# A change to a kernel

A Trainium2 kernel in raw Bass. Each change is traced through the code before it is run; then its result is given, and at the end why.

## The inputs

From the reference program:

~~~python
D_MODEL = 1024
BATCH = 1
SEQ = 512
DEPTH = 2
N_A = DEPTH // 2
N_B = DEPTH - N_A
N_HEADS = 16
HEAD_DIM = D_MODEL // N_HEADS
CONV_W = 31
FFN_DIM = 2816
FFN_CONV_W = 3
PLE_DIM = 256
Q_BLOCK = 128
LN_EPS = 1e-5
DN_ALPHA = (2.0 * DEPTH) ** 0.25
DN_BETA = (8.0 * DEPTH) ** -0.25
DEPTH_2 = 1
HEAD_DIM_2 = 64
ROPE_DIM = HEAD_DIM_2 // 4
ROPE_THETA = 500000.0
DIFF_HEADS = 4
DIFF_V_DIM = 2 * HEAD_DIM_2
NSA_HEADS = 8
NSA_KV_HEADS = 2
NSA_GROUP = NSA_HEADS // NSA_KV_HEADS
N_BRANCH = 3
CMP_BLOCK = 32
CMP_STRIDE = 16
CMP_HIDDEN = 4 * HEAD_DIM_2
SEL_BLOCK = 64
SEL_TOP_N = 16
WINDOW = 512
D_FF = 2816
SEL_Q_CHUNK = 64
MIX_WIDTH = DIFF_HEADS * DIFF_V_DIM + NSA_HEADS * HEAD_DIM_2
IN_SIZES = (DIFF_HEADS * 2 * HEAD_DIM_2, DIFF_HEADS * 2 * HEAD_DIM_2, DIFF_HEADS * DIFF_V_DIM,
            NSA_HEADS * HEAD_DIM_2) + (NSA_KV_HEADS * HEAD_DIM_2,) * 6 + (NSA_HEADS * N_BRANCH,)
IN_WIDTH = sum(IN_SIZES)
EPS = 1e-6
NEG_INF = -1e30
FORCE_SCORE = 1e9
def setup_inputs(seed=0):
    out = dict(first_inputs(seed))
    for name, value in second_inputs(seed + 1).items():
        if name != "x":
            out[name + "_2"] = value
    return out
def setup_inputs(seed=0):
    import zlib
    import numpy as np
    out = dict(_drawn_inputs(seed))
    spreads = {}
    factors = {'a_pw1_b': 4.302,
     'a_ln_g': 4.801,
     'a_ln_b': 4.452,
     'ffn_conv_b': 6.452,
     'lambda_k2_2': 40.875,
     'cmp_pe_k_2': 25.554,
     'a_pw2_b': 3.458}
    for name, (base, spread) in spreads.items():
        noise = np.random.default_rng([zlib.crc32(name.encode()), seed]).standard_normal(out[name].shape)
        drawn = base * np.exp(spread * noise) if base else spread * noise
        out[name] = jnp.asarray(drawn.astype(out[name].dtype))
    for name, factor in factors.items():
        out[name] = (out[name] * factor).astype(out[name].dtype)
    return out
~~~

## The kernel

This version passes the check below. Parts that the changes do not touch are left out, as marked.

~~~python
from contextlib import ExitStack
import concourse.bass as bass
from concourse import mybir
F32 = mybir.dt.float32
F32R = mybir.dt.float32r
BF16 = mybir.dt.bfloat16
ACT = mybir.ActivationFunctionType
ALU = mybir.AluOpType
AX_X = mybir.AxisListType.X
P = 128
S = 512
D = 1024
KT = D // P
# ... lines 14 to 19 left out
QT = S // P
DH = 64
# ... lines 22 to 25 left out
SLOTS = 4
LEAD = SLOTS - 1
CMP_BLOCK = 32
CMP_STRIDE = 16
NC = S // CMP_STRIDE - 1
CMP_HID = 256
PAIRS = CMP_BLOCK // 2
NSA_HEADS = 8
DIFF_HEADS = 4
COUNTS = [("pw1", 2 * KT), ("pw2", KT)]
for _l in range(2):
    if _l == 1:
        COUNTS += [("qkv", 3 * KT), ("wo", KT)]
# ... lines 39 to 46 stand in the diff
    CHUNK[_n] = NCHUNKS
    NCHUNKS += _k
PARAMS = [("pw1_ba", KT), ("pw1_bg", KT), ("dw_w", KT * CONV_W), ("dw_b", KT), ("aln_g", KT), ("aln_b", KT),
          ("pw2_b", KT), ("mix_g0", KT), ("mix_b0", KT), ("mix_g1", KT), ("mix_b1", KT),
          ("fcw0", FT * FCONV_W), ("fcb0", FT), ("fcw1", FT * FCONV_W), ("fcb1", FT),
          ("ffn_g0", KT), ("ffn_b0", KT), ("ffn_g1", KT), ("ffn_b1", KT),
          ("ff1_pre", KT), ("ff1_post", KT), ("mix_pre", KT), ("mix_post", KT), ("ff2_pre", KT), ("ff2_post", KT),
          ("subln", 1), ("pe_k", PAIRS), ("pe_v", PAIRS), ("w2_k", 2 * DH), ("w2_v", 2 * DH),
# ... lines 55 to 60 left out
CONSTS = [("ident", P), ("mean", P), ("negtri", P), ("negone", P), ("perm", P), ("swap", P), ("maskS", P), ("maskC", P),
# ... lines 62 to 67 left out
TILE_W = [512, 384, 256, 128]
TILE_BANK = [0, 1, 2, 1]
# ... lines 70 to 73 left out
ITEMS = [("copy", "kc", 0), ("copy", "vc", 0), ("rope", "ks", 0), ("turn", "vs", 0), ("rope", "kw", 0),
# ... lines 75 to 79 left out
ROPES = [i for i, it in enumerate(ITEMS) if it[0] == "rope"]
# ... lines 81 to 94 left out
PAIRED = 3
LAMBDA_INIT = 0.2
def build_block(nc, ws, xT, pT, params, consts, rope, w1, out):
    with ExitStack() as ctx:
        def sb(name, shape, dt=F32):
            return ctx.enter_context(nc.sbuf_tensor(name, shape, dt))
        def sem(name):
            return ctx.enter_context(nc.semaphore(name))
# ... lines 103 to 110 left out
        x_squares, = overlay([("x_squares", [P, KT, S], F32)])
        xL = sb("xL", [P, KT, S], F32R)
        tmp = sb("tmp", [P, 10, S])
# ... lines 114 to 131 left out
        _, pf, pH, pL = overlay([("pgap", [P, 18944], F32), ("pf", [P, 2, S], F32), ("pH", [P, 2, S], F32R),
# ... lines 133 to 149 left out
        ps = [banks[:, i, :] for i in range(8)]
        def pc(name, n=0, w=1):
            return par[:, bass.ds(PCOL[name] + n, w)]
        def cc(name, w=P):
            return con[:, CCOL[name]:CCOL[name] + w]
# ... lines 155 to 157 left out
        raw_loaded = [sem(f"raw_loaded{j}") for j in range(SLOTS)]
        high_ready = sem("high_ready")
        low_ready = sem("low_ready")
        chunk_done = sem("chunk_done")
# ... lines 162 to 168 left out
        centered = sem("centered")
        squared = sem("squared")
        sumsq = sem("sumsq")
# ... lines 172 to 180 left out
        conv_done = sem("conv_done")
        conv_free = sem("conv_free")
        c_ready = sem("c_ready")
        res_scaled = sem("res_scaled")
        p_loaded = sem("p_loaded")
        p_high = sem("p_high")
        p_ready = sem("p_ready")
# ... lines 188 to 193 stand in the diff
        gate_act = sem("gate_act")
        h_made = sem("h_made")
        h_high = sem("h_high")
        h_ready = sem("h_ready")
        q_free = sem("q_free")
        qkv_copied = sem("qkv_copied")
        z_ready = sem("z_ready")
# ... lines 201 to 262 left out
        def _(sp_e):
# ... lines 264 to 270 left out
            for c in range(2, SLOTS):
                sp_e.dma_start(raw[:, c, :], ws[c]).then_inc(raw_loaded[c], 16)
            def load(t, j):
                c = t * SLOTS + j
                sp_e.wait_ge(chunk_done, c - SLOTS + 1)
                sp_e.dma_start(raw[:, j, :], ws[bass.ds(c, 1)].rearrange("o p n -> (o p) n"))\
                    .then_inc(raw_loaded[j], 16)
            with sp_e.Fori(1, NCHUNKS // SLOTS) as t:
                for j in range(SLOTS):
                    load(t, j)
            for j in range(NCHUNKS % SLOTS):
                load(NCHUNKS // SLOTS, j)
            for n in range(KT):
# ... lines 284 to 304 stand in the diff
        LNORM = ["conf", "mix0", "ffn0", "mix1", "ffn1"]
        FULL = {n: i for i, n in enumerate(["pw2", "down0", "wo", "down1", "down2", "wout", "down3"])}
        XV = {n: i for i, n in enumerate(["in", "mix0", "ffn0", "mix1", "ff1_pre", "mix_pre", "mixer",
                                          "ff2_pre"])}
        XH = {n: i for i, n in enumerate(["in", "mix0", "ffn0", "mix1", "ff1_pre", "mix_pre", "mixer", "ff2_pre"])}
        NUNITS = DIFF_HEADS + NSA_HEADS
        SRC = {n: i for i, n in enumerate(["conf", "mix0", "ffn0", "mix1", "ffn1", "ff1_post", "mix_post",
                                           "ff2_post"])}
        @block.tensor
        def _(pe):
            def three(bank, w, rh, rl, start, stop, c=None):
                slot, cols = w
                pe.matmul(bank, wH[:, slot, cols], rh, start=start, stop=False)
                pe.matmul(bank, wH[:, slot, cols], rl, start=False, stop=False)
                return pe.matmul(bank, wL[:, slot, cols], rh, start=False, stop=stop)
            def tile_product(bank, c, slot, rH=xH, rL=xL):
                pe.wait_ge(low_ready, c + 1)
                for k in range(KT):
                    mm = three(bank, (slot, slice(k * P, k * P + P)), rH[:, k, :], rL[:, k, :],
                               k == 0, k == KT - 1)
                mm.then_inc(chunk_done, 1)
            def first_pair(b0, b1, c, xname, norm=None):
                pe.wait_ge(low_ready, c + 2)
                for k in range(KT):
                    pe.wait_ge(x_ready, 8 * XV[xname] + k + 1)
                    cols = slice(k * P, k * P + P)
                    for i, b in enumerate((b0, b1)):
                        mm = three(b, ((c + i) % SLOTS, cols), xH[:, k, :], xL[:, k, :], k == 0, k == KT - 1)
                        if k == KT - 1:
                            mm.then_inc(chunk_done, 1)
                    if norm:
                        one_square(norm, k, 5)
            def full_product(name, nk, rH, rL, ready, ready_base, banks_free):
                c0 = CHUNK[name]
                def one_k(k, j, first=False, last=False):
                    pe.wait_ge(low_ready, c0 + k + 1)
# ... lines 341 to 344 left out
                    for n in range(8):
                        if first:
                            banks_free(n)
                        mm = three(ps[n][:], (slot, slice(n * P, n * P + P)), rh, rl, first, last)
                        if last and n < 7:
                            mm.then_inc(bank_done, 1)
                    mm.then_inc(chunk_done, 1)
                before = 1 + (nk - 2) % SLOTS
# ... lines 353 to 360 left out
            def mean_product(name, src):
                i = SRC[name]
                if src is xf:
                    for m in range(PAIRED):
                        pe.wait_ge(paired, PAIRED * (i - 1) + m + 1)
                        pe.matmul(ps[0][:], cc("mean"), tmp[:, m, :], start=m == 0, stop=False)
                    for n in range(2 * PAIRED, KT):
                        pe.wait_ge(src_ready, 8 * i + n + 1)
                        mm = pe.matmul(ps[0][:], cc("mean"), src[:, n, :], start=False, stop=n == KT - 1)
                    mm.then_inc(mean_ready, 1)
                    return
                for n in range(KT):
                    pe.wait_ge(src_ready, 8 * i + n + 1)
                    mm = pe.matmul(ps[0][:], cc("mean"), src[:, n, :], start=n == 0, stop=n == KT - 1)
                mm.then_inc(mean_ready, 1)
# ... lines 376 to 378 left out
            def one_square(name, n, bank):
                pe.wait_ge(squared, 8 * NORM[name] + n + 1)
                pe.matmul(ps[bank][:], cc("mean"), sq[n % 2], start=n == 0, stop=n == KT - 1).then_inc(sumsq, 1)
            def post_sumsq(name):
                squares = squares_of(name)
                pe.wait_ge(src_ready, 8 * SRC[name] + 2)
                for m in range(PAIRED):
                    pe.wait_ge(paired, PAIRED * (SRC[name] - 1) + m + 1)
                    pe.matmul(ps[1][:], cc("mean"), squares[:, 2 * m, :], start=m == 0, stop=False)
                for n in range(2 * PAIRED, KT):
                    pe.wait_ge(squared, 8 * NORM[name] + n + 1)
                    mm = pe.matmul(ps[1][:], cc("mean"), squares[:, n, :], start=False, stop=n == KT - 1)
                mm.then_inc(sumsq, 8)
                if name != "ff2_post":
                    keep_warm(7, 26)
            def sumsq_product(name, bank):
                for n in range(KT):
                    one_square(name, n, bank)
                keep_warm(7, 18)
            def ffn(inst, xname, ple_tiles=0):
                c0 = CHUNK[f"gateup{inst}"]
                def gate_and_up(f, j, c):
                    pe.wait_ge(h_made, f + (24 * inst + 1))
                    tile_product(ps[2 * j][:], c, (c0 + 2 * j) % SLOTS)
                    tile_product(ps[2 * j + 1][:], c + 1, (c0 + 2 * j + 1) % SLOTS)
                if ple_tiles:
                    pe.wait_ge(h_made, 24 * inst + 1)
# ... lines 406 to 412 stand in the diff
                        gate_and_up(t * 2 + j, j, t * 4 + (c0 + 2 * j))
                def banks_free(n):
# ... lines 415 to 440 stand in the diff
                tile_product(ps[2 * j + 1][:], n * 2 + 1, 2 * j + 1)
            def conv_taps(n, j):
                pe.wait_ge(glu_banks_free, n + 3)
                pe.wait_ge(diag_ready, n * PE_TAPS + PE_TAPS)
                pe.wait_ge(conv_free, n + 1)
                for tap in range(PE_TAPS):
                    mm = pe.matmul(ps[4 + j][:], diag[:, j, tap, :], gpad[:, j, tap:tap + S], start=tap == 0,
                                   stop=tap == PE_TAPS - 1)
                mm.then_inc(conv_done, 1)
            pe.sem_inc(conv_done, 2)
            first_pair(ps[0][:], ps[1][:], 0, "in")
            with pe.Fori(0, KT // 2 - 1) as t:
                glu_products(t * 2 + 1, 1)
                conv_taps(t * 2, 0)
                glu_products(t * 2 + 2, 0)
                conv_taps(t * 2 + 1, 1)
            glu_products(KT - 1, 1)
            conv_taps(KT - 2, 0)
            conv_taps(KT - 1, 1)
            mean_product("conf", tmp)
# ... lines 461 to 467 stand in the diff
            sumsq_product("ffn0", 1)
            c0 = CHUNK["qkv"]
            def project(p, j, which):
                if which != 1 and p:
                    pe.wait_ge(q_free, p * 4 + (which + 1))
                elif p > 1:
                    pe.wait_ge(m_ready, p - 1)
                bank = 5 if p == 0 else 7 - which % 2
                tile_product(ps[bank][:], p * 3 + (c0 + which), (c0 + 3 * p + which) % SLOTS)
            def turn_values(p, j):
                pe.wait_ge(qkv_copied, p * 4 + 3)
                for kt in range(QT):
                    mm = pe.transpose(ps[7][:, kt * P:kt * P + P], vT[:, kt * P:kt * P + P], cc("ident"))
                mm.then_inc(vt_ready, 1)
            def scores(p, j):
# ... lines 483 to 488 left out
                for kt in range(QT):
                    for h in range(2):
                        r = slice(DH * h, DH * h + DH)
                        o = TILE_COL[kt]
                        mm = pe.matmul(ps[3 * h + TILE_BANK[kt]][:, o:o + TILE_W[kt]], kT[r, j, kt * P:kt * P + P],
                                       qT[r, j, kt * P:S], start=False, stop=False, skip_group_check=True)
                        if kt == QT - 1:
                            mm.then_inc(z_ready, 1)
# ... lines 497 to 539 left out
            first_pair(ps[7][:], ps[6][:], c0, "ffn0")
            project(0, 0, 2)
            turn_values(0, 0)
            for p in range(KT):
                pair(p, p % 2, p < KT - 1, first=p == 0)
            pe.wait_ge(a_ready, 6 * KT)
            pe.wait_ge(qkv_copied, 4 * KT)
            def wo_free(n):
                if n == 6:
# ... lines 549 to 555 stand in the diff
            sumsq_product("ffn1", 1)
            ffn(2, "ff1_pre")
            post_sumsq("ff1_post")
            c0 = CHUNK["hybrid"]
            def project_item(i):
                b = item_bank(i)
                if bank_before(i):
                    pe.wait_ge(item_read[b], bank_before(i))
                tile_product(ps[b], c0 + i, (c0 + i) % SLOTS)
            def second_step(i):
                b = item_bank(i)
                pe.wait_ge(item_read[b], TAKEN[i])
                if ITEMS[i][0] == "rope":
                    mm = pe.matmul(ps[b], cc("perm"), pre[:, ROPES.index(i) % 2, :], start=True, stop=True)
                else:
                    for t in range(QT):
                        mm = pe.transpose(ps[b][:, t * P:t * P + P], vturn0[:, t * P:t * P + P], cc("ident"))
                mm.then_inc(second_done, 1)
            def hidden_layer():
                pe.wait_ge(blocks_ready, 2)
                pe.wait_ge(w1_loaded, 32)
                for pair_ in range(PAIRS):
                    for kv, blk in ((0, blk_k), (1, blk_v)):
                        mm = pe.matmul(ps[1][DH * kv:DH * kv + 2 * NC, 0:CMP_HID],
# ... lines 580 to 582 left out
                        if pair_ == PAIRS - 1:
                            mm.then_inc(hid_psum, 1)
            def turn_hidden():
                pe.wait_ge(hid_ready, 2)
                for kv in range(2):
                    r = slice(DH * kv, DH * kv + 2 * NC)
                    for m in range(2):
                        mm = pe.transpose(ps[(2, 5)[kv]][:, m * 2 * NC:(m + 1) * 2 * NC], hid[r, m * P:(m + 1) * P],
                                          con[r, CCOL["ident"] + DH * kv:CCOL["ident"] + DH * kv + 2 * NC])
                    mm.then_inc(hid_psum, 1)
            def second_layer():
# ... lines 594 to 598 left out
                for m in range(2):
                    mm = pe.matmul(ps[4][0:DH, 0:DH], hidT[:, 2 + m, :, :].rearrange("p g c -> p (g c)"),
                                   pc("w2_v", DH * m, DH), start=m == 0, stop=m == 1, skip_group_check=True)
                mm.then_inc(hid_psum, 1)
            def scores2(i, q, k):
                for part in (SCORE_ORDER[:2], SCORE_ORDER[2:]):
# ... lines 605 to 610 left out
                    for m, qt in part:
                        r = slice(DH * m, DH * m + DH)
                        o, w = tile_col(m, qt), qt * P + P
                        if (m, qt) == (1, 1):
                            pe.wait_ge(s_ready[0], QT * i + SCORE_POS[0].index(1) + 1)
                        pe.matmul(ps[tile_bank(m, qt)][:, o:o + w], q[r, qt * P:qt * P + P], k[r, 0:w],
                                  start=False, stop=False, skip_group_check=True).then_inc(s_ready[m], 1)
            def turn_maps(i):
                nsa = i >= DIFF_HEADS
                base = QT * i if not nsa else QT * DIFF_HEADS + 8 * (i - DIFF_HEADS)
                for part, tiles in enumerate(((3,), (2, 0), (1,))):
                    pe.wait_ge(weights_ready, base + (1, 3, 4)[part] * (2 if nsa else 1))
                    for m in range(2 if nsa else 1):
                        for qt in tiles:
                            o, f = tile_col(m, qt), PROB_COL[qt]
                            for kt in range(qt + 1):
                                mm = pe.transpose(ps[tile_bank(m, qt)][:, o + kt * P:o + kt * P + P],
                                                  prob[:, m, f + kt * P:f + kt * P + P], cc("ident"))
                    mm.then_inc(turned, 1)
            def weigh_differential(h):
# ... lines 631 to 634 left out
                for qt in range(QT):
                    for kt in range(qt + 1):
                        mm = pe.matmul(ps[5][:, qt * P:qt * P + P], turned_block(0, kt, qt), dvN[:, h % 2, kt, :],
                                       start=qt == 0 and kt == 0, stop=False, skip_group_check=True)
                mm.then_inc(o_ready, 1)
            def compressed_scores():
# ... lines 641 to 643 left out
                for j in range(4):
                    for qt in range(QT):
                        for g in range(2):
                            r = slice(DH * g, DH * g + DH)
                            o = (j * QT + qt) * 32
                            mm = pe.matmul(ps[7 - g][:, o:o + NC], nqT[r, j, qt * P:qt * P + P], kcC[r, 0:NC],
                                           start=j == 0 and qt == 0, stop=False, skip_group_check=True)
                            if j == 3 and qt == QT - 1:
                                mm.then_inc(cmp_scored, 1)
            def turn_compressed(j):
# ... lines 654 to 657 left out
                for qt in range(QT):
                    mm = pe.transpose(ps[7][0:DH, qt * P:qt * P + P],
                                      pc_n[:, j, qt, :, :].rearrange("p g c -> p (g c)"), cc("ident"))
                mm.then_inc(cmp_turned, 1)
            def turn_head(n):
# ... lines 663 to 668 left out
                for qt in range(QT):
                    mm = pe.transpose(ps[b][:, qt * P:qt * P + P], oN[:, qt, n * P:n * P + P], cc("ident"))
                mm.then_inc(o_turned, 1)
            def weigh_pair(i):
                j, branch = (i - DIFF_HEADS) // 2, (i - DIFF_HEADS) % 2
                v, bank = (vsN, vwN)[branch], ps[sum_bank(j)]
# ... lines 675 to 696 left out
            for i in range(2):
                pe.wait_ge(item_read[item_bank(i)], 1)
                pe.matmul(ps[3 + i], cc("swap"), kcvc[:, i, :], start=True, stop=True).then_inc(swapped, 1)
# ... lines 700 to 712 left out
            for h in range(DIFF_HEADS):
# ... lines 714 to 716 left out
                pe.wait_ge(roped, ROPES.index(8 + 3 * h) + 1)
# ... lines 718 to 752 left out
        def _(act):
            def load_p(layer):
                act.dma_start(pf[:], pT[layer].rearrange("(k p) t -> p k t", p=P)).then_inc(p_loaded, 16)
            def high(c, t=0):
                act.wait_ge(raw_loaded[c % SLOTS], t * 16 + 16 * (c // SLOTS + 1))
                act.activation(wH[:, c % SLOTS, :], raw[:, c % SLOTS, :], ACT.Copy).then_inc(high_ready, 1)
            def high_after(c, t=0):
                act.wait_ge(chunk_done, t * SLOTS + (c + 1))
                high(c + LEAD, t)
            def highs(name):
                c0, n = CHUNK[name], dict(COUNTS)[name] - 1
                n = min(n, NCHUNKS - LEAD - c0)
                with act.Fori(0, n // SLOTS) as t:
                    for j in range(SLOTS):
                        high_after(c0 + j, t)
                act.preload_act_table_set("natural_log_exp_and_others")
                for j in range(n // SLOTS * SLOTS, n):
                    high_after(c0 + j)
            for c in range(2):
                high(c)
            for n in range(KT):
                act.wait_ge(x_loaded[n], 16)
                act.activation(xH[:, n, :], xf[:, n, :], ACT.Copy).then_inc(x_high, 1)
            for c in range(2, LEAD):
                high(c)
            act.wait_ge(in_loaded, 32)
            load_p(0)
            act.activation(identB, cc("ident"), ACT.Copy).then_inc(const_ready, 1)
            act.activation(tri[:, 0, :], cc("negtri"), ACT.Copy).then_inc(const_ready, 1)
            act.activation(tri[:, 1, :], cc("negone"), ACT.Copy).then_inc(const_ready, 1)
            act.activation(maskSB, cc("maskS"), ACT.Copy).then_inc(const_ready, 1)
            act.activation(maskCB, cc("maskC"), ACT.Copy).then_inc(const_ready, 1)
            for n, f in (("ff1_post", 0.5), ("ff2_post", 0.5), ("subln", 1.0 - LAMBDA_INIT)):
                w = dict(PARAMS)[n]
                act.activation(pc(n, 0, w), pc(n, 0, w), ACT.Copy, scale=f).then_inc(const_ready, 1)
            def one_square(name, n, src):
                i = NORM[name]
# ... lines 790 to 795 stand in the diff
                    one_square(name, n, src)
            def square_and_high(name, n):
                one_square(name, n, xf)
                act.activation(xH[:, n, :], xf[:, n, :], ACT.Copy, scale=pc(name, n)).then_inc(x_high, 1)
            def inverse_std(name, bank, eps):
                i = NORM[name]
                act.wait_ge(sumsq, 8 * i + 8)
                if DIVIDING[name]:
                    act.wait_ge(normed, 8 * DIVIDING[name])
                act.activation(rstd[:], ps[bank][:], ACT.Ln, bias=cc("eps", 2)[:, eps:eps + 1]).then_inc(log_ready, 1)
                act.wait_ge(log_ready, i + 1)
                act.activation(rstd[:], rstd[:], ACT.Exp, scale=-0.5).then_inc(rstd_ready, 1)
# ... lines 808 to 815 stand in the diff
                for n in range(KT + 2):
                    if name == "ffn1":
                        if n < KT:
                            act.wait_ge(normed, 8 * DIVIDING[name] + n + 1)
                            act.activation(src[:, n, :], src[:, n, :], ACT.Identity, bias=pc(b, n))\
                                .then_inc(affine, 2)
                        if n == 3:
                            high_after(CHUNK[before] + dict(COUNTS)[before] - 1)
                        if 1 <= n <= KT:
                            act.wait_ge(affine, 16 * li + 2 * n)
                            square_and_high("ff1_pre", n - 1)
                        continue
                    if name != "conf":
                        if n < KT:
                            act.wait_ge(normed, 8 * DIVIDING[name] + n + 1)
                            act.activation(xH[:, n, :], src[:, n, :], ACT.Identity, bias=pc(b, n)).then_inc(x_high, 1)
                        if n >= 2:
# ... lines 833 to 840 stand in the diff
                        act.activation(src[:, n, :], src[:, n, :], ACT.Silu, scale=pc(g, n), bias=pc(b, n))\
                            .then_inc(affine, 1)
                        act.wait_ge(affine, 2 * n + 1)
                        act.activation(cH[:, n, :], src[:, n, :], ACT.Copy).then_inc(affine, 1)
# ... lines 845 to 857 stand in the diff
                    act.activation(pH[:, k, :], pf[:, k, :], ACT.Copy).then_inc(p_high, 1)
            def ffn(inst):
                c0 = CHUNK[f"gateup{inst}"]
                act.preload_act_table(ACT.Silu)
                with act.Fori(0, FT // 2) as t:
                    for j in range(2):
                        f = t * 2 + j
                        high_after(c0 + 2 * j, t)
                        if inst < 2:
                            act.wait_ge(h_made, t * 2 + (24 * inst + j + 1))
                            act.activation(tmp[:, j, :], ps[2 * j][:], ACT.Identity,
# ... lines 869 to 871 left out
                            act.activation(tmp[:, j, :], tmp[:, j, :], ACT.Silu).then_inc(gate_act, 1)
                        else:
                            act.wait_ge(gate_scaled, t * 2 + (FT * (inst - 2) + j + 1))
                            act.activation(tmp[:, j, :], tmp[:, j, :], ACT.Silu).then_inc(gate_act, 1)
                        high_after(c0 + 2 * j + 1, t)
                        act.wait_ge(h_made, t * 2 + (24 * inst + 2 + j + 1))
                        act.activation(hH[:, bass.ds(f, 1), :].rearrange("p o t -> p (o t)"), tmp[:, 2 + j, :],
                                       ACT.Copy).then_inc(h_high, 1)
                highs(f"down{inst}")
            act.preload_act_table(ACT.Sigmoid)
            with act.Fori(0, KT // 2) as t:
                for j in range(2):
# ... lines 884 to 889 left out
                    act.activation(sq[j], ps[2 * j][:], ACT.Sigmoid, bias=pc("pw1_bg", t * 2 + j)).then_inc(glu_sig, 1)
# ... lines 891 to 898 left out
            def copy_qkv(p, j, which):
                act.wait_ge(chunk_done, CHUNK["qkv"] + 3 * p + which + 1)
                if which == 0:
                    act.activation(qT[:, j, :], ps[7][:], ACT.Copy, scale=DH ** -0.5).then_inc(qkv_copied, 1)
                elif which == 1:
                    act.activation(kT[:, j, :], ps[6][:], ACT.Copy).then_inc(qkv_copied, 1)
                else:
                    act.activation(vT[:], ps[7 if p else 5][:], ACT.Copy).then_inc(qkv_copied, 1)
# ... lines 907 to 909 left out
            def copy_values(p, j):
                act.wait_ge(vt_ready, p + 1)
                act.activation(vN[:, j, :, :].rearrange("p a b -> p (a b)"), ps[7][:], ACT.Copy).then_inc(qkv_copied, 1)
# ... lines 913 to 925 left out
            def softplus_high(p, h):
                act.wait_ge(sp_ready, p * 6 + (3 * h + 3))
                act.activation(spH[:, h, :], lg[:, h, :], ACT.Copy).then_inc(sp_high, 1)
# ... lines 929 to 934 left out
            def pair(p, j, more, first=False):
# ... lines 936 to 950 left out
                act.activation(mH[:, bass.ds(p, 1), :].rearrange("p o t -> p (o t)"), ps[6][:], ACT.Copy)\
                    .then_inc(m_high, 1)
                if more:
                    copy_values(p + 1, 1 - j)
            act.sem_inc(q_free, 1)
            for which in range(3):
                copy_qkv(0, 0, which)
# ... lines 958 to 966 stand in the diff
            layer_norm("ffn1", xf, "ffn_g1", "ffn_b1", "down1")
            def pre_norm(name, base, before):
                for n in range(KT):
                    if n == 3:
                        high_after(CHUNK[before] + dict(COUNTS)[before] - 1)
                    act.wait_ge(updated, base + n + 1)
                    square_and_high(name, n)
                inverse_std(name, 5, 1)
            def post_norm(name):
                for n in range(KT):
                    act.wait_ge(src_ready, 8 * SRC[name] + n + 1)
                    act.activation(squares_of(name)[:, n, :], tmp[:, n, :], ACT.Square).then_inc(squared, 1)
                inverse_std(name, 1, 1)
            inverse_std("ff1_pre", 5, 1)
            ffn(2)
            act.wait_ge(chunk_done, CHUNK["down2"] + FT)
# ... lines 983 to 985 left out
            post_norm("ff1_post")
            pre_norm("mix_pre", 0, "down2")
            c0 = CHUNK["hybrid"]
            def copy_turned_item(i):
                kind, name, h = ITEMS[i]
# ... lines 991 to 1024 left out
            act.activation(kcC[:, 0:NC], ps[3][:, 0:NC], ACT.Copy).then_inc(hid_ready, 1)
            for g in range(2):
                r = slice(32 * g, 32 * g + 32)
                act.activation(vcBD[r, DH * g:DH * g + DH], ps[4][r, 0:DH], ACT.Copy).then_inc(hid_ready, 1)
# ... lines 1029 to 1036 left out
            def copy_turned(i):
# ... lines 1038 to 1045 left out
                act.activation(AT[:, 0:g, 0, 0:2, :].rearrange("p g k c -> p g (k c)"),
                               ps[4].rearrange("p (g c) -> p g c", g=2)[:, 0:g, :], ACT.Copy).then_inc(at_ready, 1)
# ... lines 1048 to 1076 left out
            for i in range(DIFF_HEADS, MAPS + 1):
# ... lines 1078 to 1080 left out
                if j and not branch:
                    act.wait_ge(o_turned, j)
                    act.activation(xH[:, 2 * j - 2, :], ps[sum_bank(j)], ACT.Copy, scale=pc("subln")).then_inc(x_high, 1)
# ... lines 1084 to 1090 left out
                if j and not branch:
                    act.wait_ge(o_ready, DIFF_HEADS + j)
                    act.activation(xH[:, 2 * j - 1, :], ps[sum_bank(j - 1)], ACT.Copy).then_inc(x_high, 1)
# ... lines 1094 to 1099 left out
        def _(dve):
# ... lines 1101 to 1103 left out
            for c in range(2):
                dve.wait_ge(high_ready, c + 1)
                dve.tensor_tensor(wL[:, c, :], raw[:, c, :], fp(wH[:, c, :]), ALU.subtract).then_inc(low_ready, 1)
# ... lines 1107 to 1111 left out
            def take_banks(name, fn):
                for n in range(KT):
                    if n < 7:
                        dve.wait_ge(bank_done, 7 * FULL[name] + n + 1)
                    else:
                        dve.wait_ge(chunk_done, CHUNK[name] + dict(COUNTS)[name])
                    fn(n)
            def add_residual(name, n):
                dve.tensor_tensor(xf[:, n, :], ps[n][:], xf[:, n, :], ALU.add).then_inc(src_ready, 1)
# ... lines 1121 to 1124 left out
            def normalise(name, dst, src, finish, lag, g=None):
                dve.wait_ge(rstd_ready, NORM[name] + 1)
                for n in range(KT + lag):
                    if n < KT and g:
                        dve.scalar_tensor_tensor(dst[:, n, :], src[:, n, :], pc(g, n), rstd[:], ALU.mult,
                                                 ALU.mult).then_inc(normed, 1)
                    elif n < KT:
                        dve.tensor_tensor(dst[:, n, :], src[:, n, :], rstd[:], ALU.mult).then_inc(normed, 1)
# ... lines 1133 to 1138 left out
            def layer_norm(name, src, g=None, b=None):
                if name != "conf":
                    g, b = f"{name[:3]}_g{name[3]}", f"{name[:3]}_b{name[3]}"
                li = LNORM.index(name)
                dve.wait_ge(mean_ready, li + 1)
                for n in range(KT):
                    dve.tensor_tensor(src[:, n, :], src[:, n, :], ps[0][:], ALU.subtract).then_inc(centered, 1)
                def finish(n):
                    if name == "ffn1":
                        pre_low("ff1_pre", n)
                    elif name == "conf":
                        dve.wait_ge(affine, 2 * n + 2)
                        dve.tensor_tensor(cL[:, n, :], src[:, n, :], fp(cH[:, n, :]), ALU.subtract).then_inc(c_ready, 1)
                    else:
                        dve.wait_ge(x_high, 8 * XH[name] + n + 1)
                        dve.scalar_tensor_tensor(xL[:, n, :], src[:, n, :], pc(b, n), fp(xH[:, n, :]), ALU.add,
                                                 ALU.subtract).then_inc(x_ready, 1)
                normalise(name, src, src, finish, 3 if name == "ffn1" else 2, g)
            def ple(layer):
                for k in range(2):
                    dve.wait_ge(p_high, 2 * layer + k + 1)
                    i = dve.tensor_tensor(pL[:, k, :], pf[:, k, :], fp(pH[:, k, :]), ALU.subtract)
                    if k == 1:
                        i.then_inc(p_ready, 1)
# ... lines 1163 to 1171 stand in the diff
                    dve.scalar_tensor_tensor(xf[:, n, :], xf[:, n, :], ALPHA, g_n, ALU.mult, ALU.add)\
                        .then_inc(ple_free, 1)
                dve.wait_ge(ple_free, KT * layer + KT)
            def ffn(inst):
                c0 = CHUNK[f"gateup{inst}"]
                dve.sem_inc(h_made, 2)
                if inst >= 2:
                    dve.wait_ge(rstd_ready, NORM[("ff1_pre", "ff2_pre")[inst - 2]] + 1)
                with dve.Fori(0, FT // 2) as t:
                    for j in range(2):
                        f = t * 2 + j
                        if inst < 2:
                            dve.wait_ge(tap2, t * 2 + (FT * inst + j + 1))
                            for tap in (1, 0):
                                back = FCONV_W - 1 - tap
                                dve.scalar_tensor_tensor(tmp[:, j, back:S], ps[2 * j][:, 0:S - back],
                                                         pc(f"fcw{inst}", f * FCONV_W + tap), tmp[:, j, back:S],
                                                         ALU.mult, ALU.add).then_inc(tap10, 1)
                                if tap == 1:
                                    dve.wait_ge(tap10, t * 4 + (2 * FT * inst + 2 * j + 1))
                        else:
                            dve.wait_ge(chunk_done, t * 4 + (c0 + 2 * j + 1))
                            dve.wait_ge(h_made, t * 2 + (24 * inst + j + 1))
                            dve.tensor_tensor(tmp[:, j, :], ps[2 * j][:], rstd[:], ALU.mult).then_inc(gate_scaled, 1)
                        dve.wait_ge(gate_act, t * 2 + (FT * inst + j + 1))
                        dve.wait_ge(chunk_done, t * 4 + (c0 + 2 * j + 2))
                        dve.tensor_tensor(tmp[:, 2 + j, :], ps[2 * j + 1][:], tmp[:, j, :], ALU.mult).then_inc(h_made, 1)
# ... lines 1199 to 1204 left out
            with dve.Fori(0, KT // 2) as t:
                for j in range(2):
# ... lines 1207 to 1209 left out
                    dve.wait_ge(chunk_done, t * 4 + (2 * j + 2))
                    dve.scalar_tensor_tensor(gpad[:, j, CONV_W - 1:], ps[2 * j + 1][:], pc("pw1_ba", n), sq[j],
                                             ALU.add, ALU.mult).then_inc(glu_banks_free, 1)
# ... lines 1213 to 1229 left out
                    dve.tensor_tensor(conv, conv, rstd[:], ALU.add).then_inc(taps, 1)
                    dve.wait_ge(taps, t * (2 * DVE_STEPS) + (DVE_STEPS * j + DVE_STEPS))
                    dve.wait_ge(conv_done, n + 3)
                    dve.tensor_tensor(conv, conv, ps[4 + j][:], ALU.add).then_inc(conv_free, 1)
# ... lines 1234 to 1236 left out
            for n in range(KT):
                dve.tensor_scalar(xf[:, n, :], xf[:, n, :], ALPHA, pc("pw2_b", n), ALU.mult, ALU.add).then_inc(res_scaled, 1)
# ... lines 1239 to 1246 left out
            dve.wait_ge(affine, 16 * LNORM.index("ffn0") + 16)
            for n in range(KT):
                dve.tensor_scalar(xf[:, n, :], xf[:, n, :], ALPHA, None, ALU.mult).then_inc(res_scaled, 1)
            def softplus(p, h):
                dve.wait_ge(ln_ready, p * 2 + (h + 1))
                for b, off, w in BANKS3:
                    dve.scalar_tensor_tensor(lg[:, h, off:off + w], ps[3 * h + b][:, 0:w], 0.0, lg[:, h, off:off + w],
                                             ALU.max, ALU.add).then_inc(sp_ready, 1)
# ... lines 1255 to 1276 left out
            def add_squares(name, n):
                if n >= 3 and n % 2:
                    s = squares_of(name)
                    dve.wait_ge(squared, 8 * NORM[name] + n - 1)
                    dve.tensor_tensor(s[:, n - 3, :], s[:, n - 3, :], s[:, n - 2, :], ALU.add).then_inc(paired, 1)
            def copy_product(name, n):
                dve.tensor_copy(tmp[:, n, :], ps[n][:]).then_inc(src_ready, 1)
                add_squares(name, n)
            def scale_product(name, n):
                dve.tensor_tensor(tmp[:, n, :], ps[n][:], rstd[:], ALU.mult).then_inc(src_ready, 1)
                add_squares(name, n)
            def post_norm(name, following=None):
                dve.wait_ge(rstd_ready, NORM[name] + 1)
# ... lines 1290 to 1309 left out
            def take_item(i):
                kind, name, h = ITEMS[i]
# ... lines 1312 to 1323 left out
            def finish_copy(i):
                dve.wait_ge(swapped, i + 1)
                blk = (blk_k, blk_v)[i]
                for odd in range(2):
                    r = slice(DH * odd, DH * odd + DH)
                    for g in range(2):
                        src = kcvc[r, i, :] if g == odd else ps[3 + i][r, :]
                        src = src.rearrange("p (c s two) -> p s c two", s=8, two=2)
# ... lines 1332 to 1337 left out
            def finish_rope(i):
                kind, name, h = ITEMS[i]
# ... lines 1340 to 1401 left out
            def scale_weights(i):
                j, branch = (i - DIFF_HEADS) // 2, (i - DIFF_HEADS) % 2
                base = 2 * DIFF_HEADS + 2 * (i - DIFF_HEADS)
# ... lines 1405 to 1491 left out
def lay_out(inputs):
# ... lines 1493 to 1512 left out
    for l in range(2):
# ... lines 1514 to 1516 left out
        proj = a["ple_w_proj"][l].reshape(2, P, 2, 4, P).transpose(2, 1, 3, 0, 4).reshape(2, P, 8 * P)
# ... lines 1518 to 1575 left out
    for base in (0, DH):
# ... lines 1577 to 1596 left out
~~~

## The check

Each version is built for the chip and then run in the instruction-level simulator with its race detector on. The run must end, and the outputs must be finite and agree with the reference within bounds. A version can fail by a data race, a semaphore race, a deadlock, NaN or inf, wrong values, a read of memory that it has not written, or a refusal by the build. The simulator fills memory that was never written with NaN and refuses most reads of bytes that still belong to an earlier tile.

## Change 1, to the kernel above

~~~diff
--- before.py
+++ after.py
@@ -39,8 +39,9 @@
     COUNTS += [(f"ple{_l}", KT + 2), (f"gateup{_l}", 2 * FT), (f"down{_l}", FT)]
 COUNTS += [("gateup2", 2 * FT), ("down2", FT), ("hybrid", 7 + 3 * DIFF_HEADS + 4), ("wout", KT), ("gateup3", 2 * FT),
            ("down3", FT)]
-PLE_ORDER = [("gate", 0), ("gate", 1), ("proj", 0), ("gate", 2), ("gate", 3), ("gate", 4), ("gate", 5), ("proj", 1),
-             ("gate", 6), ("gate", 7)]
+PLE_ORDER = [("proj", 0), ("proj", 1)] + [("gate", n) for n in range(KT)]
+GATE_BANK = [0, 1, 0, 1, 0, 1, 6, 7]
+PROJ_BANK = [None, None, 6, 7, 2, 3, 4, 5]
 CHUNK = {}
 NCHUNKS = 0
 for _n, _k in COUNTS:
@@ -188,6 +189,8 @@
         ple_sig = sem("ple_sig")
         ple_mul = sem("ple_mul")
         ple_free = sem("ple_free")
+        proj_kept = sem("proj_kept")
+        sq_paired = sem("sq_paired")
         tap2 = sem("tap2")
         tap10 = sem("tap10")
         gate_scaled = sem("gate_scaled")
@@ -284,21 +287,36 @@
                 sp_e.wait_ge(updated, 16 + n + 1)
                 sp_e.dma_start(out[n * P:n * P + P, :], xf[:, n, :]).then_inc(out_done, 16)
             sp_e.wait_ge(out_done, 16 * KT)
+        NORM = {n: i for i, n in enumerate(["conf", "mix0", "ffn0", "mix1", "ffn1", "ff1_pre", "ff1_post",
+                                            "mix_pre", "mix_post", "ff2_pre", "ff2_post"])}
         @block.gpsimd
         def _(pool):
             def split(t, j):
                 pool.wait_ge(high_ready, t * SLOTS + (j + 1))
                 pool.tensor_tensor(wL[:, j, :], raw[:, j, :], fp(wH[:, j, :]), ALU.subtract).then_inc(low_ready, 1)
+            def splits(lo, hi):
+                with pool.Fori(lo // SLOTS, hi // SLOTS) as t:
+                    for j in range(SLOTS):
+                        split(t, j)
+            def pair_squares(layer):
+                t = CHUNK[f"ple{layer}"] // SLOTS
+                for j in range(SLOTS - 1):
+                    split(t, j)
+                for m in range(PAIRED):
+                    pool.wait_ge(squared, 8 * NORM[f"mix{layer}"] + 2 * m + 2)
+                    pool.tensor_tensor(x_squares[:, 2 * m, :], x_squares[:, 2 * m, :], x_squares[:, 2 * m + 1, :], ALU.add)\
+                        .then_inc(sq_paired, 1)
+                split(t, SLOTS - 1)
             pool.wait_ge(low_ready, 2)
             for j in range(2, SLOTS):
                 split(0, j)
-            with pool.Fori(1, NCHUNKS // SLOTS) as t:
-                for j in range(SLOTS):
-                    split(t, j)
+            splits(SLOTS, CHUNK["ple0"])
+            pair_squares(0)
+            splits(CHUNK["ple0"] + SLOTS, CHUNK["ple1"])
+            pair_squares(1)
+            splits(CHUNK["ple1"] + SLOTS, NCHUNKS // SLOTS * SLOTS)
             for j in range(NCHUNKS % SLOTS):
                 split(NCHUNKS // SLOTS, j)
-        NORM = {n: i for i, n in enumerate(["conf", "mix0", "ffn0", "mix1", "ffn1", "ff1_pre", "ff1_post",
-                                            "mix_pre", "mix_post", "ff2_pre", "ff2_post"])}
         def squares_of(name):
             return mixer_squares if name == "mix_post" else x_squares
         DIVIDING = {n: len([m for m in list(NORM)[:i] if not m.endswith("pre")]) for n, i in NORM.items()}
@@ -406,7 +424,7 @@
                     pe.wait_ge(ple_sig, ple_tiles - 2)
                 first_pair(ps[0][:], ps[1][:], c0, xname, xname if inst >= 2 else None)
                 if ple_tiles:
-                    pe.wait_ge(ple_sig, ple_tiles)
+                    pe.wait_ge(ple_mul, ple_tiles - 2)
                 gate_and_up(1, 1, c0 + 2)
                 with pe.Fori(1, FT // 2) as t:
                     for j in range(2):
@@ -415,26 +433,41 @@
                     if n == 0:
                         pe.wait_ge(h_made, 24 * inst + 24)
                 full_product(f"down{inst}", FT, hH, hL, h_ready, FT * inst, banks_free)
+            def project_p(layer, half, ms):
+                c = CHUNK[f"ple{layer}"] + half
+                pe.wait_ge(low_ready, c + 1)
+                for m in ms:
+                    bank = PROJ_BANK[4 * half + m] or 4 + m
+                    for k in range(2):
+                        cols = slice((2 * m + k) * P, (2 * m + k) * P + P)
+                        mm = three(ps[bank][:], (c % SLOTS, cols), pH[:, k, :], pL[:, k, :], k == 0, k == 1)
+                return mm
+            def paired_sumsq(layer):
+                i = NORM[f"mix{layer}"]
+                for m in range(PAIRED):
+                    pe.wait_ge(sq_paired, PAIRED * layer + m + 1)
+                    pe.matmul(ps[1][:], cc("mean"), x_squares[:, 2 * m, :], start=m == 0, stop=False)
+                for n in range(2 * PAIRED, KT):
+                    pe.wait_ge(squared, 8 * i + n + 1)
+                    mm = pe.matmul(ps[1][:], cc("mean"), x_squares[:, n, :], start=False, stop=n == KT - 1)
+                mm.then_inc(sumsq, 8)
             def ple(layer, xname):
+                c0 = CHUNK[f"ple{layer}"]
                 pe.wait_ge(p_ready, layer + 1)
+                project_p(layer, 0, range(4)).then_inc(chunk_done, 1)
+                paired_sumsq(layer)
+                project_p(layer, 1, (0, 1))
+                pe.wait_ge(proj_kept, 2 * layer + 2)
+                project_p(layer, 1, (2, 3)).then_inc(chunk_done, 1)
                 pe.wait_ge(rstd_ready, NORM[xname] + 1)
-                c0 = CHUNK[f"ple{layer}"]
-                first_pair(ps[0][:], ps[1][:], c0, xname)
-                for i, (kind, n) in enumerate(PLE_ORDER[2:]):
-                    c = c0 + 2 + i
-                    if kind == "gate":
-                        if n >= 4:
-                            pe.wait_ge(ple_sig, KT * layer + n - 3)
-                        tile_product(ps[n % 4][:], c, c % SLOTS)
-                        continue
-                    pe.wait_ge(low_ready, c + 1)
-                    if n:
-                        pe.wait_ge(ple_mul, KT * layer + 4)
-                    for m in range(4):
-                        for k in range(2):
-                            cols = slice((2 * m + k) * P, (2 * m + k) * P + P)
-                            mm = three(ps[4 + m][:], (c % SLOTS, cols), pH[:, k, :], pL[:, k, :], k == 0, k == 1)
-                    mm.then_inc(chunk_done, 1)
+                first_pair(ps[0][:], ps[1][:], c0 + 2, xname)
+                for n in range(2, KT):
+                    c = c0 + 2 + n
+                    if n < 6:
+                        pe.wait_ge(ple_sig, KT * layer + n - 1)
+                    else:
+                        pe.wait_ge(ple_mul, KT * layer + n - 3)
+                    tile_product(ps[GATE_BANK[n]][:], c, c % SLOTS)
             def glu_products(n, j):
                 pe.wait_ge(glu_banks_free, n + 1)
                 tile_product(ps[2 * j][:], n * 2, 2 * j)
@@ -461,7 +494,6 @@
             sumsq_product("conf", 1)
             full_product("pw2", KT, cH, cL, c_ready, 0, lambda n: None)
             mean_product("mix0", xf)
-            sumsq_product("mix0", 1)
             ple(0, "mix0")
             ffn(0, "mix0", KT)
             mean_product("ffn0", xf)
@@ -549,7 +581,6 @@
                     pe.wait_ge(m_ready, KT)
             full_product("wo", KT, mH, mL, m_ready, 0, wo_free)
             mean_product("mix1", xf)
-            sumsq_product("mix1", 1)
             ple(1, "mix1")
             ffn(1, "mix1", 2 * KT)
             mean_product("ffn1", xf)
@@ -790,6 +821,19 @@
                 if 8 * i + n - 1 > 0:
                     act.wait_ge(sumsq, 8 * i + n - 1)
                 act.activation(sq[n % 2], src[:, n, :], ACT.Square).then_inc(squared, 1)
+            def mix_squares(name, src, base):
+                layer = int(name[3])
+                c0 = CHUNK[f"ple{layer}"]
+                p_parts(layer)
+                high_after(c0 - 1)
+                for n in range(KT):
+                    if n == 4:
+                        high(c0 + LEAD)
+                    act.wait_ge(centered, base + (n + 1))
+                    act.activation(x_squares[:, n, :], src[:, n, :], ACT.Square).then_inc(squared, 1)
+                act.wait_ge(chunk_done, c0 + 1)
+                for m in range(2):
+                    act.activation(tmp[:, 4 + m, :], ps[4 + m][:], ACT.Copy).then_inc(proj_kept, 1)
             def squares(name, src, ready, base):
                 for n in range(KT):
                     act.wait_ge(ready, base + (n + 1))
@@ -808,8 +852,9 @@
             def layer_norm(name, src, g, b, before=None):
                 li = LNORM.index(name)
                 if name in ("mix0", "mix1"):
-                    p_parts(int(name[3]))
-                squares(name, src, centered, 8 * li)
+                    mix_squares(name, src, 8 * li)
+                else:
+                    squares(name, src, centered, 8 * li)
                 inverse_std(name, 1, 0)
                 if name == "conf":
                     act.preload_act_table(ACT.Silu)
@@ -833,8 +878,11 @@
                             act.wait_ge(x_ready, 8 * XV[name] + n - 1)
                             act.activation(src[:, n - 2, :], src[:, n - 2, :], ACT.Identity, bias=pc(b, n - 2))\
                                 .then_inc(affine, 2)
-                        if n == 3:
-                            high_after(CHUNK[before] + dict(COUNTS)[before] - 1)
+                        if name == "ffn0":
+                            if n == 3:
+                                high_after(CHUNK[before] + dict(COUNTS)[before] - 1)
+                        elif n in (3, 6):
+                            high(CHUNK[f"ple{name[3]}"] + LEAD + n // 3)
                         continue
                     if n < KT:
                         act.wait_ge(normed, n + 1)
@@ -845,13 +893,14 @@
             def ple(layer):
                 c0 = CHUNK[f"ple{layer}"]
                 act.preload_act_table(ACT.Sigmoid)
-                for i, (kind, n) in enumerate(PLE_ORDER):
+                for n in range(KT):
+                    i = 2 + n
                     act.wait_ge(chunk_done, c0 + i + 1)
-                    if kind == "gate":
-                        if n >= 4:
-                            act.wait_ge(ple_free, KT * layer + n - 3)
-                        act.activation(tmp[:, n % 4, :], ps[n % 4][:], ACT.Sigmoid).then_inc(ple_sig, 1)
-                    high_after(c0 + i)
+                    if n >= 4:
+                        act.wait_ge(ple_free, KT * layer + n - 3)
+                    act.activation(tmp[:, n % 4, :], ps[GATE_BANK[n]][:], ACT.Sigmoid).then_inc(ple_sig, 1)
+                    if n:
+                        high_after(c0 + i)
             def p_parts(layer):
                 act.wait_ge(p_loaded, 16 * layer + 16)
                 for k in range(2):
@@ -958,9 +1007,9 @@
             copy_values(0, 0)
             for p in range(KT):
                 pair(p, p % 2, p < KT - 1, first=p == 0)
-            highs("wo")
             act.wait_ge(m_ready, KT)
             load_p(1)
+            highs("wo")
             layer_norm("mix1", xf, "mix_g1", "mix_b1", "wo")
             ple(1)
             ffn(1)
@@ -1163,9 +1212,11 @@
             def ple_tiles(layer):
                 for n in range(KT):
                     dve.wait_ge(ple_sig, KT * layer + n + 1)
-                    dve.wait_ge(chunk_done, CHUNK[f"ple{layer}"] + PLE_ORDER.index(("proj", n // 4)) + 1)
                     g_n = tmp[:, n % 4, :]
-                    dve.tensor_tensor(g_n, ps[4 + n % 4][:], g_n, ALU.mult).then_inc(ple_mul, 1)
+                    proj = tmp[:, 4 + n, :] if n < 2 else ps[PROJ_BANK[n]][:]
+                    if n < 2:
+                        dve.wait_ge(proj_kept, 2 * layer + n + 1)
+                    dve.tensor_tensor(g_n, proj, g_n, ALU.mult).then_inc(ple_mul, 1)
                     if n == 0:
                         dve.wait_ge(affine, 16 * LNORM.index(f"mix{layer}") + 16)
                     dve.wait_ge(ple_mul, KT * layer + n + 1)
~~~

### Trace

1. The diff, hunk by hunk.
- `PLE_ORDER` becomes proj 0, proj 1, gates 0..7; `GATE_BANK` and `PROJ_BANK` are new.
- Semaphores `proj_kept` and `sq_paired` are new.
- `NORM` moves above the Pool block. Pool's chunk loop is cut at `ple0` and `ple1`, with in-place adds on `x_squares`.
- PE `ffn`: the second guard becomes `ple_mul`.
- PE: `project_p`, `paired_sumsq` and a new `ple`; two `sumsq_product` calls go.
- ACT: `mix_squares` writes `x_squares` and `tmp[:, 4:6]`; high splits are moved in `layer_norm` and `ple`.
- ACT: `load_p(1)` moves before `highs("wo")`.
- DVE `ple_tiles`: new proj sources, and the `chunk_done` wait is removed.

2. Chunk numbers, with FT = 22: pw1 0, pw2 16, ple0 24, gateup0 34, down0 78, qkv 100, wo 124, ple1 132, gateup1 142, down1 186, gateup2 208, down2 252, hybrid 274 (23 chunks), wout 297, gateup3 305, down3 349, end 371. Both 24 and 132 are multiples of 4. Pool splits 2, 3; t=1..5 (4..23); 24, 25, 26, three adds, 27; t=7..32 (28..131); 132..134, adds, 135; t=34..91 (136..367); then 368..370. Every chunk is split once, in order, so the count `low_ready` stays true.

3. Are the ACT high splits still complete and ordered? `highs("pw2")` has n=7 and makes 19..25. `high_after(23)` waits `chunk_done` 24 and makes 26. At n=4 `high(27)` refills slot 3, whose reader was chunk 23, already awaited. In `layer_norm`, n=3 gives 24+3+1 = 28 and n=6 gives 29. In `ple`, n=1..7 calls `high_after(27..33)`, making 30..36. The FFN starts with `high_after(34)`, making 37. There is no gap or repeat. `ffn0` keeps its own call at n=3.

4. Do the bare `high(28)` and `high(29)` overwrite weights in use? Slot 0 was read by chunk 24, and ACT has passed `act.wait_ge(chunk_done, c0 + 1)`, which is 25. Slot 1 was read by chunk 25, and nothing on ACT waits for 26 directly. However, `high(29)` waits for `raw_loaded[1]` at 128, and SP issues that load only after `chunk_done` 29-4+1 = 26. The full DMA count implies its issue, so the path holds. Pool's `wL[1]` write follows `high_ready` 30. That closes both.

5. Squares. ACT writes `x_squares[n]` and raises `squared` (base 8 for mix0, 24 for mix1). Pool's m=0 waits 10, m=1 waits 12, m=2 waits 14, so both addends exist. PE takes pairs 0, 2, 4 after `sq_paired` 1, 2, 3 (4, 5, 6 for layer 1), and singles 6, 7 after `squared` 15, 16. `sumsq` rises by 8, reaching the 16 that `inverse_std` wants; ffn0's first square waits 15. Pool touches only SBUF fp32 and its own partitions, so the cross-core hazard in the Trainium skill's GPSIMD page does not arise.

6. Who else owns the `x_squares` bytes? The overlay gives it 16 KiB, while `pf` starts after a gap of 18944*4 = 75776 bytes, so `pH` and `pL`, live now, lie elsewhere if overlays share a base. Readers of the product operands have finished, since `centered` follows `mean_ready`, behind the whole product on PE. `hH` is written only after the gates, well past `sumsq`. The overlay helper is left out.

7. PSUM banks. Half 0: `None or 4+m` gives 4, 5, then 6, 7. Their old contents were read before PE passed `mean_product`, which waits `src_ready` through tile 8. The sum goes to bank 1. Half 1, m=0,1: banks 2, 3. PE waits `proj_kept` 2, then writes 4, 5; ACT's copies of 4 and 5 are finished by then. Gates 0, 1 use banks 0, 1 after `rstd_ready`, so the mean and Ln reads are over.

8. Gate reuse. n=2 (bank 0) waits `ple_sig` 1; n=5 (bank 1) waits 4, gate 3. n=6 (bank 6) waits `ple_mul` 3, so proj 2 has been read; n=7 waits 4, so proj 3 has been read. In the FFN, banks 0, 1 wait `ple_sig` 6, gates 4 and 5. Banks 2, 3 wait `ple_mul` 6, so proj 4 and 5 are consumed. Layer 1 shifts all by 8. Down products reuse banks 4..7 only after `h_made`, behind DVE's last tile.

9. DVE lost its proj `chunk_done` wait. Does anything replace it? `ple_sig` n+1 follows `chunk_done` c0+n+3, beyond both proj chunks (c0+2). For n=0,1 it waits `proj_kept` 1, 2 and reads `tmp[:, 4+n]`. The sigmoid slots are `tmp[:, 0:4]`, and the conf readers of tmp 4, 5 ended before pw2 finished. There is no overlap.

10. Deadlock. PE now waits `p_ready` before `paired_sumsq`, so rstd depends on DVE having made `pL`. ACT runs `p_parts` before its squares, so `p_high` arrives. DVE's call of `ple(layer)` is in left-out lines; after `normalise` it would form a cycle with `rstd_ready`. The function is separate from `ple_tiles`, which fits an earlier call, but the printed lines do not decide it. The other chain is sound: ACT waits `chunk_done` 25, PE needs `low_ready` 25, and Pool splits chunk 24 before its adds. Chunk 27 follows the adds and is needed only at `first_pair`, with `low_ready` 28.

11. `load_p(1)` still waits `m_ready` KT, which falls after the last attention pair. It no longer waits for wo chunks, whose operands are `mH`, `mL`; the old position followed only chunk 130, so chunk 131 was already unprotected. `wo_free` requires `m_ready` KT too, so the early wait forms no cycle. Placement of `mH` and `mL` is left out.

12. Values. `project_p` uses columns (2m+k)*P, matching `transpose(2, 1, 3, 0, 4)`, half first, then m, k. Gate n is chunk c0+2+n, as in `PLE_ORDER`. The packing loop is left out, though a list of (kind, n) is evidently what orders it. Regrouping the squares alters only rounding.

13. The printed dependencies close. The riskiest new access is `high(29)` into a slot without its own `chunk_done` wait, closed by SP's `sp_e.wait_ge(chunk_done, c - SLOTS + 1)`. The main residual doubt is where DVE calls `ple`, a possible deadlock that no printed line establishes. The forecast is a pass.

Verdict before the run: it passes the check (chance of passing: 78 in 100).

### Result

The version passed the check. It also gave the right result on a Trainium2 chip.

## Why change 1 passed

A near version deadlocked:

~~~text
DeadlockException: Deadlock detected!
simulate(): machine quiescent with 19 timeline(s) still parked — deadlock:
  Core 0: DVE waits for ACT, ACT waits for PE, PE waits for DVE.
  The program has branches, so an instruction said to be still to come may never run.
  Core 0: DVE is stuck at I-9430 (TensorScalarPtr, kernel.py:1203): x_high (Sem118) is 15 and must be >= 16. ACT I-6925 (Activation, kernel.py:876) would add 1, but comes 2 instructions after I-6922, where ACT is stuck; 48 more instructions would add to it.
  Core 0: ACT is stuck at I-6922 (EventSemaphore,
~~~

From that version to this one:

~~~diff
--- before.py
+++ after.py
@@ -883,5 +883,5 @@
                                 high_after(CHUNK[before] + dict(COUNTS)[before] - 1)
                         elif n in (3, 6):
-                            high_after(CHUNK[f"ple{name[3]}"] + n // 3)
+                            high(CHUNK[f"ple{name[3]}"] + LEAD + n // 3)
                         continue
                     if n < KT:
~~~

The place most easily broken is the weight split that ACT makes inside `layer_norm`, between two `x_high` increments. The passing version calls `high(CHUNK[f"ple{name[3]}"] + LEAD + n // 3)`, which makes chunks 28 (n = 3) and 29 (n = 6) for layer 0. It waits only for `raw_loaded`. SP issues the load of chunk 29 after `chunk_done` 26, that is, once both `proj` chunks 24 and 25 are done. PE reaches that before `first_pair`, so nothing waits on the gates, and the last reader of slot 1 (chunk 25) has finished.

The near version wrote `high_after(CHUNK[...] + n // 3)`. It makes the same chunks, but at n = 6 it waits for `chunk_done` 27. Chunk 26 is gate 0, finished by `first_pair` only after its last k, which waits `x_ready` 16. DVE gives that after `x_high` 16, and at n = 6 ACT has made 8 + 7 = 15. The message prints that: "x_high (Sem118) is 15 and must be >= 16", with ACT stuck 2 instructions before I-6925. ACT's semaphore is cut off in the message, but it says that ACT waits for PE, and of the two waits in `high_after` (`chunk_done` and `raw_loaded`) PE raises only `chunk_done`. At n = 3 the near version's wait, 26, can be met.

The rule comes from the code: with LEAD = SLOTS - 1, `high_after` waits for one chunk more than slot reuse needs.

The trace in hindsight. The forecast was right. Step 4 decided it: it recounted `high(28)` and `high(29)`, `raw_loaded[1]` at 128 and SP's wait for 26, and closed the overwrite. It treated the bare `high` only as a race risk. Neither it nor step 10 showed that the 26 is reachable before ACT's last `x_high`, which is what the near version got wrong.

Step 9's "ended before pw2" rests on left-out lines of `full_product`. Step 6 rests on the left-out overlay helper, step 12 on the left-out packing loop, and step 11 leaves `mH` and `mL` unplaced. Step 10 left open where DVE calls `ple`; the passing run settles that no cycle forms there. The correct result on the chip agrees with the values.

To carry over. When a split or load ahead is moved into a loop that still owes operands to the next product, compute which chunk each of its waits needs and check that this chunk can finish without a later trip of the same loop. Check slot reuse separately, through the load's own wait.
